# A change to a kernel

A Trainium2 kernel in raw Bass for eight cores. Each change is traced through the code before it is run; then its result is given, and at the end why.

## The inputs

From the reference program:

~~~python
D_MODEL = 1024
BATCH = 8
SEQ = 4096
DEPTH = 1
CHUNK = 64
MEM_LEN = 256
GLA_HEADS = 4
GLA_DK = D_MODEL // 2
GLA_DV = D_MODEL
GLA_HDK = GLA_DK // GLA_HEADS
GLA_HDV = GLA_DV // GLA_HEADS
GLA_GATE_RANK = 16
GLA_GATE_TEMP = 16.0
POOL_WINDOWS = (2, 4, 8, 16)
POOL_GROUPS = len(POOL_WINDOWS)
POOL_WIDTH = D_MODEL // 2
POOL_GROUP_DIM = POOL_WIDTH // POOL_GROUPS
XA_HEADS = 4
XA_HEAD_DIM = 128
XA_WIDTH = XA_HEADS * XA_HEAD_DIM
N_BRANCH = 3
D_FF = 2816
EPS = 1e-6
IN_SPLITS = (GLA_DK, GLA_DK, GLA_DV, GLA_DV, GLA_GATE_RANK, POOL_WIDTH, XA_WIDTH, N_BRANCH * D_MODEL)
IN_WIDTH = sum(IN_SPLITS)
def setup_inputs(seed: int = 0) -> dict:
    key = jax.random.key(seed)
    ks = jax.random.split(key, 32)
    L = DEPTH
    def dense(k, shape, fan_in):
        return jax.random.normal(k, shape, jnp.float32) * (fan_in ** -0.5)
    def gain(k, n):
        return 1.0 + 0.02 * jax.random.normal(k, (L, n), jnp.float32)
    return {
        "x": jax.random.normal(ks[0], (BATCH, SEQ, D_MODEL), jnp.float32),
        "mem": jax.random.normal(ks[1], (BATCH, MEM_LEN, D_MODEL), jnp.float32),
        "ffn1_pre_g": gain(ks[2], D_MODEL),
        "ffn1_w_in": dense(ks[3], (L, D_MODEL, 2 * D_FF), D_MODEL),
        "ffn1_w_out": dense(ks[4], (L, D_FF, D_MODEL), D_FF),
        "ffn1_post_g": gain(ks[5], D_MODEL),
        "mix_pre_g": gain(ks[6], D_MODEL),
        "w_in": dense(ks[7], (L, D_MODEL, IN_WIDTH), D_MODEL),
        "w_fu": dense(ks[8], (L, GLA_GATE_RANK, GLA_DK), GLA_GATE_RANK),
        "b_f": 0.1 * jax.random.normal(ks[9], (L, GLA_DK), jnp.float32),
        "gla_norm_g": gain(ks[10], GLA_DV),
        "w_pool": dense(ks[11], (L, POOL_GROUPS, POOL_GROUP_DIM, POOL_GROUP_DIM), POOL_GROUP_DIM),
        "pool_scale": gain(ks[12], POOL_WIDTH),
        "mem_norm_g": gain(ks[13], D_MODEL),
        "w_mem_kv": dense(ks[14], (L, D_MODEL, 2 * XA_WIDTH), D_MODEL),
        "w_up_gla": dense(ks[15], (L, GLA_DV, D_MODEL), GLA_DV),
        "w_up_pool": dense(ks[16], (L, POOL_WIDTH, D_MODEL), POOL_WIDTH),
        "w_up_xattn": dense(ks[17], (L, XA_WIDTH, D_MODEL), XA_WIDTH),
        "w_o": dense(ks[18], (L, D_MODEL, D_MODEL), D_MODEL),
        "mix_post_g": gain(ks[19], D_MODEL),
        "ffn2_pre_g": gain(ks[20], D_MODEL),
        "ffn2_w_in": dense(ks[21], (L, D_MODEL, 2 * D_FF), D_MODEL),
        "ffn2_w_out": dense(ks[22], (L, D_FF, D_MODEL), D_FF),
        "ffn2_post_g": gain(ks[23], D_MODEL),
        "final_g": gain(ks[24], D_MODEL),
    }
~~~

## The kernel

This version passes the check below. Parts that the changes do not touch are left out, as marked.

~~~python
import numpy as np
from contextlib import ExitStack
import concourse.bass as bass
import concourse.mybir as mybir
from concourse.bass_utils import run_bass_kernel_spmd
F32 = mybir.dt.float32
BF16 = mybir.dt.bfloat16
AF = mybir.ActivationFunctionType
ALU = mybir.AluOpType
AX = mybir.AxisListType
D = 1024
S_LEN = 4096
T = 1024
U = 512
NT = S_LEN // T
NB = U // 128
DFF = 2816
FC = DFF // 128
MEM = 256
INW = 7184
EPS = 1e-6
NSLOT = 5
# ... lines 23 to 25 left out
NX = 12
# ... lines 27 to 33 left out
    def tick(self, *name):
        self.n += 1
        if name:
            self[name if len(name) > 1 else name[0]] = self.n
        return 1
# ... lines 39 to 74 left out
def emit(nc, P, A, V, ntiles):
    def din(name, shape):
        return nc.dram_tensor(name, shape, F32, kind="ExternalInput").ap()
    x = din("x", [S_LEN, D])
    mem = din("mem", [MEM, D])
    W = {
        "w1_in": din("ffn1_w_in", [D, 2 * DFF]), "w1_out": din("ffn1_w_out", [DFF, D]),
        "w2_in": din("ffn2_w_in", [D, 2 * DFF]), "w2_out": din("ffn2_w_out", [DFF, D]),
# ... lines 83 to 89 stand in the diff
    W["up_pool"] = din("w_up_pool", [512, D])
    W["up_xattn"] = din("w_up_xattn", [512, D])
    W["w_o"] = din("w_o", [D, D])
    gains = {n: din(n, [D]) for n in ("ffn1_pre_g", "ffn1_post_g", "mix_pre_g", "mix_post_g",
                                      "ffn2_pre_g", "ffn2_post_g", "final_g", "mem_norm_g")}
    gng_d = din("gng", [128, 8])
# ... lines 96 to 101 stand in the diff
        def sb(name, shape, dt):
            return es.enter_context(nc.sbuf_tensor(name, shape, dt))
        def sem(name):
            return es.enter_context(nc.semaphore(name))
        xres = sb("xres", [128, NX, D], F32)
# ... lines 107 to 116 stand in the diff
        ssx = sb("ssx", [128, 3, NB], F32)
        rsp = sb("rsp", [128, NB], F32)
# ... lines 119 to 122 left out
        mask = sb("mask", [128, U], BF16)
        gng = sb("gng_t", [128, 8], F32)
# ... lines 125 to 136 stand in the diff
        den = sb("den", [128, 2, 4], F32)
        rden = sb("rden", [128, 2, 4], F32)
        uT2 = sb("uT", [128, FC * T], BF16)
        uT = uT2[:].rearrange("p (j t) -> p j t", j=FC)
        lo = [0]
        def part(n):
            a = uT2[:, lo[0]:lo[0] + n]
            lo[0] += n
            return a
        oreg = part(8192)
# ... lines 147 to 153 stand in the diff
        qT = part(2048).rearrange("p (h t) -> p h t", h=4)
        kreg = part(4096)
        kt = kreg[:, 0:2048].rearrange("p (b d) -> p b d", b=4)
# ... lines 157 to 171 left out
        osq = hbuf[:].rearrange("p b (j t) -> p b j t", j=8)
# ... lines 173 to 175 left out
        psb = [es.enter_context(nc.psum_tensor(f"ps{i}", [128, 512], F32)) for i in range(8)]
        def psum16(i):
            return psb[i][:].bitcast(BF16)
        pe_done = sem("pe_done")
        act_done = sem("act_done")
        dve_done = sem("dve_done")
        const_in = sem("const_in")
        ident_in = sem("ident_in")
        wpool_in = sem("wpool_in")
# ... lines 185 to 193 left out
        def kept_at(slab):
            if slab[0] == "up_xattn" or slab[0] == "w_in" and slab[3] >= 4112 + 2048:
# ... lines 196 to 201 stand in the diff
        for i, slab in enumerate(plan):
            if slab[0] != "kv":
# ... lines 204 to 209 stand in the diff
            return gain_in[n % NG], 16 * (n // NG + 1)
# ... lines 211 to 218 left out
        def xslot(u, b):
            return (u * NB + b) % NX
# ... lines 221 to 234 left out
        def out_bank(stage, n, b):
            if stage == "mix":
                return (4 + 4 * n + b) % 8
            return (bank_base(stage, 0) + 4 - 4 * n + b) % 8
        def sync_program(sp):
            def load_gain(n):
                if n >= NG:
                    sp.wait_ge(dve_done, V["gain used", n - NG])
                i = n % NG
                sp.dma_start(out=gbuf[:, i, :], in_=gains[gplan[n]].partition_broadcast(128)).then_inc(gain_in[i], 16)
            def load_x(n):
                s = n % NX
                if n >= NX:
                    sp.wait_ge(*y_fill((n - NX) // NB, (n - NX) % NB))
                sp.dma_start(out=xres[:, s, :], in_=x[n * 128:(n + 1) * 128, :]).then_inc(x_in[s], 16)
# ... lines 250 to 254 left out
            def keep_weights(upto):
                while stored[0] < min(upto, len(plan)):
                    i = stored[0]
                    stored[0] += 1
                    slab = plan[i]
                    if slab not in kept or kept[slab][1] != i:
                        continue
                    c = kept[slab][0]
                    _, k0, nk, c0, nc_ = slab
                    if c >= NSTORE:
                        sp.wait_ge(w_kept[c % NSTORE], 16 * (c // NSTORE))
                    sp.wait_ge(*slot_fill(i))
# ... lines 267 to 282 stand in the diff
            load_gain(1)
            first = 0
            for m in range(ntiles):
# ... lines 286 to 290 left out
                if m == 0:
                    for n in (8, 9, 10, 11):
# ... lines 293 to 298 stand in the diff
                first += ffn[0]
                keep_weights(first + 12)
# ... lines 301 to 305 left out
                if m + 1 < ntiles:
                    load_gain(gain_no(m, "pre1_next"))
                first += ffn[1]
# ... lines 309 to 314 stand in the diff
                            load_x(n0 + b - 1 + NX)
                    if n0 + 3 + NX < nblocks:
                        load_x(n0 + 3 + NX)
            for n in range(max(0, nblocks - NX), nblocks):
                sp.wait_ge(*y_fill(n // NB, n % NB))
            for c in range(max(0, len(kept) - NSTORE), len(kept)):
                sp.wait_ge(w_kept[c % NSTORE], 16 * (c // NSTORE + 1))
        def pool_program(pool):
            for i, slab in enumerate(plan):
# ... lines 324 to 331 left out
                if i <= i_first:
                    src = W[name][k0 * 128:(k0 + nk) * 128, c0:c0 + nc_].rearrange("(k p) n -> p k n", p=128)
                else:
                    pool.wait_ge(w_kept[c % NSTORE], 16 * (c // NSTORE + 1))
                    src = wscr[c, :, 0:nk * nc_].rearrange("p (k n) -> p k n", k=nk)
# ... lines 337 to 343 stand in the diff
            def next_slab():
                i = slab[0]
                slab[0] += 1
                return wring[:, i % NSLOT], i
            def mm(out, lhsT, rhs, start, stop):
                return pe.matmul(out, lhsT=lhsT, rhs=rhs, start=start, stop=stop)
# ... lines 350 to 374 left out
            def hidden(m, f):
# ... lines 376 to 389 left out
                for i, (h, g, j) in enumerate(chunks[f]):
# ... lines 391 to 423 left out
                    if kv and i in (8, 9):
                        pe.wait_ge(act_done, A["hT", st, u1, i - 6])
                        transposes("mem", 0, i - 8, i - 2)
                    if kv and h == 1 and g in (2, 3) and jj == 3:
                        slab[0] = ib + 1
                        if g == 2:
                            keys(6)
# ... lines 431 to 438 stand in the diff
                        pe.wait_ge(*slot_fill(i))
# ... lines 440 to 464 left out
            def ffn_out(m, f):
# ... lines 466 to 488 left out
                def between_b(n, s, b):
                    if not more:
                        return
                    if n == 0 and s == 2 and b in (1, 3):
                        for b2 in (b - 1, b):
# ... lines 494 to 500 stand in the diff
                pv = ("ffn1", 2 * m + 1) if h == 0 else ("mix", 2 * m)
                nx = ("mix", 2 * m + 1) if h == 0 else ("ffn2", 2 * m)
                bk = [psb[(4 + i) % 8] for i in range(8)]
                def project(bank, wr, jj, name, *key):
                    for k in range(8):
                        mk = mm(bk[bank][:], wr[:, k, jj * 128:(jj + 1) * 128], hT[:, k, c0:c0 + U], k == 0, k == 7)
                    mk.then_inc(pe_done, P.tick(name, u, *key))
                def project_t(bank, wr, b, name, *key):
                    for k in range(8):
                        mk = mm(bk[bank][:], hT[:, k, c0 + b * 128:c0 + (b + 1) * 128], wr[:, k, 0:512], k == 0, k == 7)
                    mk.then_inc(pe_done, P.tick(name, u, *key))
# ... lines 512 to 515 left out
                for b in range(NB):
# ... lines 517 to 526 stand in the diff
                for hh in range(4):
                    prev_freed(1 + hh)
# ... lines 529 to 535 stand in the diff
                forget(0, 0)
                pe.wait_ge(*slot_fill(iq))
# ... lines 538 to 567 left out
                def read_memory(b, bank):
                    pe.wait_ge(act_done, A["PT", u, b])
                    for hh in range(4):
                        for mc in range(2):
                            mk = mm(bk[bank][:, hh * 128:(hh + 1) * 128], Vt[:, mc, hh * 128:(hh + 1) * 128],
                                    PT[:, 2 * hh + mc, :], mc == 0, mc == 1)
                    mk.then_inc(pe_done, P.tick("av", u, b))
                def after(*key):
                    pe.wait_ge(act_done, A[key])
# ... lines 577 to 633 left out
                after("v", u, 3, 0)
                project_t(4, wv, 2, "v", 2, 1)
# ... lines 636 to 652 stand in the diff
                def gate_out(c):
                    if c % 4 == 0:
                        wg[0], ig[0] = next_slab()
                        pe.wait_ge(*slot_fill(ig[0]))
                    if c == 0:
                        pe.wait_ge(dve_done, V["kT", u, 1])
                    elif c == 1:
                        after("kt", u)
                    else:
                        after("sg", u, c - 2)
                    project(4 + c % 2, wg[0], c % 4, "g", c)
                    P["slab used", ig[0]] = P.n
                def update(c):
                    p0 = 64 * (c % 2)
                    for hh in range(4):
                        if hh % 2 == 0:
                            if c >= 2:
                                pe.wait_ge(dve_done, V["st32", u, c - 2, hh + 1])
                            elif c == 0 and hh:
                                after("pm", u, 0)
                            elif c == 1:
                                after("pm", u, (1, 3)[hh // 2])
                        mk = mm(bk[2 * (c % 2) + hh // 2][:, (hh % 2) * 256:(hh % 2 + 1) * 256],
                                kt[p0:p0 + 64, c // 2, hh * 128:(hh + 1) * 128],
                                v_tm[p0:p0 + 64, c // 2, hh * 256:(hh + 1) * 256], True, True)
                        if hh % 2:
                            mk.then_inc(pe_done, P.tick("U", u, c, hh // 2))
# ... lines 680 to 700 left out
                after("av", u, 3)
                pool_map(3, 3)
# ... lines 703 to 712 stand in the diff
                for jg in range(2):
                    for i in (1, 2, 0):
                        src, nk = ups[i]
                        wrg, ig = next_slab()
                        wru, iu = next_slab()
                        for jj in range(4):
# ... lines 719 to 744 left out
                            mk.then_inc(pe_done, P.tick("y", u, n))
                            P["slab used", iu] = P.n
                            if n == 0:
                                for hh in range(4):
                                    if hh < 2:
                                        after("sg", u, 6 + hh)
                                    else:
                                        pe.wait_ge(dve_done, V["oT", u, 9 - hh])
                                    if hh == 0:
                                        after("osq", u, 7)
                                    for e in range(2):
                                        mk = mm(bk[4 + hh][:].rearrange("p (b t) -> p b t", b=4), ones_bf[:],
                                                osq[:, :, 2 * hh + e, :], e == 0, e == 1)
                                    mk.then_inc(pe_done, P.tick("oss", u, hh))
# ... lines 759 to 774 left out
        def act_program(act):
# ... lines 776 to 781 left out
            def dumped():
                if last_dump[0]:
                    act.wait_ge(act_done, last_dump[0])
            def square_out(stage, u, n, b):
                act.wait_ge(pe_done, P["out", stage, u, n, b])
                dumped()
                act.activation(out=dump[:, 0:512], in_=psb[out_bank(stage, n, b)][:], func=AF.Square,
                               accum_out=ssp[:, n, b:b + 1]).then_inc(act_done, A.tick("ssp", stage, u, n, b))
# ... lines 790 to 796 stand in the diff
                q = 4.0 if stage != "mix" else 1.0
                act.wait_ge(dve_done, V["ssq", stage, u])
                act.activation(out=rsp[:], in_=ssq[:], func=AF.Ln, scale=q / D, bias=q * EPS).then_inc(
                    act_done, A.tick("lnp", stage, u))
                act.wait_ge(act_done, A["lnp", stage, u])
                act.activation(out=rsp[:], in_=rsp[:], func=AF.Exp, scale=-0.5).then_inc(act_done, A.tick("rsp", stage, u))
            def rstd_x(stage, u, b0, b1, col):
                act.wait_ge(act_done, A["ssx", stage, u, b1 - 1])
                act.activation(out=rsx[:, col, b0:b1], in_=ssx[:, col, b0:b1], func=AF.Ln, scale=1.0 / D, bias=EPS).then_inc(
                    act_done, A.tick("lnx", stage, u, b0))
                act.wait_ge(act_done, A["lnx", stage, u, b0])
                act.activation(out=rsx[:, col, b0:b1], in_=rsx[:, col, b0:b1], func=AF.Exp, scale=-0.5).then_inc(
                    act_done, A.tick("rsx", stage, u, b0))
                for b in range(b0, b1):
                    A["rsx of", stage, u, b] = A.n
# ... lines 812 to 826 left out
            def hidden(m, f):
# ... lines 828 to 839 left out
                for i in range(len(chunks[f])):
                    silu(f, m, i)
                    if kv:
                        if i == 0:
                            for b in range(NB):
                                pre(st, u1, b)
                            rstd_x(st, u1, 0, 4, 0)
                        if i == 5:
# ... lines 848 to 854 stand in the diff
                        if i in (8, 9):
# ... lines 856 to 881 left out
            def ffn_out(m, f):
# ... lines 883 to 909 left out
                if f == 2 and more:
                    for b in range(NB):
                        pre(nxt, un + 1, b)
                    rstd_x(nxt, un + 1, 0, 4, 0)
# ... lines 914 to 923 stand in the diff
                nx, un = ("mix", 2 * m + 1) if h == 0 else ("ffn2", 2 * m)
                cn = U if h == 0 else 0
                bk = [psb[(4 + i) % 8] for i in range(8)]
                def evac(out, bank, name, *key, func=AF.Copy, scale=1.0):
                    act.wait_ge(pe_done, P[(name, u) + key])
                    act.activation(out=out, in_=bk[bank][:], func=func, scale=scale).then_inc(
# ... lines 930 to 936 stand in the diff
                        act_done, A.tick("sp", u, b))
# ... lines 938 to 960 left out
                def pooled(g, bank):
                    if g == 0:
# ... lines 963 to 971 stand in the diff
                    pre(nx, un, hh)
                rstd_x(nx, un, 0, 4, 0)
# ... lines 974 to 1020 left out
                act.wait_ge(pe_done, P["kt", u, 0])
                act.activation(out=kt[:, 0:2, :].rearrange("p b d -> p (b d)"), in_=psum16((4 + 5) % 8), func=AF.Copy).then_inc(
                    act_done, A.tick("kt", u))
                for g, bank in enumerate((1, 2, 6, 3)):
                    evac(mixedT[:, g, :], bank, "pm", g, func=AF.Identity, scale=psc[:, g:g + 1])
# ... lines 1026 to 1031 stand in the diff
                                       func=AF.Copy).then_inc(act_done, A.tick("st16", u, c, h2))
                def silu_g(c):
                    act.wait_ge(pe_done, P["g", u, c])
                    act.activation(out=sgT[:, c, :], in_=bk[4 + c % 2][:], func=AF.Silu).then_inc(
# ... lines 1036 to 1053 left out
                for n in range(24):
# ... lines 1055 to 1057 left out
                    act.activation(out=sigt[:, n % 2, :], in_=bk[2 * (n % 4)][:], func=AF.Sigmoid).then_inc(
                        act_done, A.tick("sig", u, n))
# ... lines 1060 to 1072 stand in the diff
                hidden(m, 1)
                ffn_out(m, 1)
# ... lines 1075 to 1078 left out
        def dve_program(dve):
# ... lines 1080 to 1088 left out
            def take_out(stage, u, n, b):
# ... lines 1090 to 1093 left out
                dve.tensor_tensor(out=ybuf[:, b, n * 512:(n + 1) * 512], in0=psb[out_bank(stage, n, b)][:],
                                  in1=gbuf[:, gain % NG, n * 512:(n + 1) * 512], op=ALU.mult).then_inc(
                    dve_done, V.tick("y", stage, u, n, b))
                V["gain used", gain] = V.n
            def sum_squares(stage, u):
# ... lines 1099 to 1107 stand in the diff
            def final(u, b):
                gain = gain_no(u // 2, "final")
# ... lines 1110 to 1117 left out
            def mem_norm():
                dve.wait_ge(*gain_fill(1))
                dve.wait_ge(act_done, A["rsx", "mem", 0, 0])
                for b in range(2):
                    dve.wait_ge(pe_done, P["tr", "ffn1", 1, b])
                    dve.scalar_tensor_tensor(out=hbuf[:, b, :], in0=xres[:, 8 + b, :], scalar=rsx[:, 2, b:b + 1],
# ... lines 1124 to 1129 stand in the diff
                base = bank_base(st, m)
                kv = m == 0 and f == 1
# ... lines 1132 to 1138 left out
                for i, (h, g, j) in enumerate(chunks[f]):
                    dve.wait_ge(pe_done, P["hid b", f, m, i])
                    dve.wait_ge(act_done, A["sa", f, m, i])
                    dve.tensor_tensor(out=uT[:, j, h * U:(h + 1) * U], in0=satmp[:, i % 2, :],
                                      in1=psb[(base + 2 * (i % 3) + 1) % 8][:], op=ALU.mult).then_inc(
                        dve_done, V.tick("u", f, m, i))
                    if kv:
                        if i == 0:
                            for b in range(NB):
# ... lines 1148 to 1153 stand in the diff
                        post(pv, up, 3)
                    if f == 2 and i in (2, 3):
# ... lines 1156 to 1160 left out
            def ffn_out(m, f):
# ... lines 1162 to 1181 left out
                    take_out(st, u1, 0, b)
                if f == 2 and more:
# ... lines 1184 to 1195 stand in the diff
                pv, up = ("ffn1", 2 * m + 1) if h == 0 else ("mix", 2 * m)
                nx, un = ("mix", 2 * m + 1) if h == 0 else ("ffn2", 2 * m)
# ... lines 1198 to 1209 stand in the diff
                        dve.tensor_reduce(out=nmax[:, b % 2, 2 * i:2 * i + 2],
                                          in_=bk[bank][:].rearrange("p (h n) -> p h n", h=2), axis=AX.X, op=ALU.max,
# ... lines 1212 to 1221 left out
                def pool(g):
# ... lines 1223 to 1236 left out
                    dve.scalar_tensor_tensor(out=mixedT[:, g, :], in0=src[:, 16:n], scalar=0.5 ** (g + 1),
                                             in1=pT_ext[:, g, 16:n], op0=ALU.mult, op1=ALU.subtract).then_inc(
                        dve_done, V.tick("mixed", u, g))
                    if u == 0:
# ... lines 1241 to 1247 stand in the diff
                        dve.tensor_tensor(out=mixedT[:, g, 0:16], in0=headf[:], in1=pT_ext[:, g, 16:32],
                                          op=ALU.subtract).then_inc(dve_done, V.tick("head", g))
                        V["mixed", u, g] = V.n
                def scan(hh):
                    dve.wait_ge(dve_done, V["la", u, hh])
                    dve.tensor_tensor_scan(out=la[:, hh, ::-1], data0=mask[:, ::-1], data1=la[:, hh, ::-1], initial=0.0,
                                           op0=ALU.mult, op1=ALU.add).then_inc(dve_done, V.tick("scan", u, hh))
                def keys(hh, bank):
                    dve.wait_ge(act_done, A["mult", u, hh])
                    dve.memset(la[:, hh, 63:U:64], 1.0).then_inc(dve_done, V.tick("ends", u, hh))
                    dve.wait_ge(pe_done, P["k", u, hh])
                    dve.wait_ge(dve_done, V["ends", u, hh])
                    dve.tensor_tensor(out=kT[:, hh, :], in0=bk[bank][:], in1=la[:, hh, :], op=ALU.mult).then_inc(
                        dve_done, V.tick("kT", u, hh))
# ... lines 1262 to 1272 stand in the diff
                forget_in(0)
                dve.wait_ge(dve_done, V["post", pv, up, 3])
# ... lines 1275 to 1377 left out
                for b in range(NB):
                    take_out("mix", u, 0, b)
            def take_o(u, c, bk):
                dve.wait_ge(pe_done, P["O", u, c])
                dve.tensor_copy(out=oT[:, :, c * 64:(c + 1) * 64],
                                in_=bk[7 - c % 2][:].rearrange("p (j t) -> p j t", j=8)).then_inc(
                    dve_done, V.tick("oT", u, c))
            dve.memset(ones_bf[:], 1.0).then_inc(dve_done, V.tick())
            dve.memset(mask[:], 1.0).then_inc(dve_done, V.tick("mask"))
            dve.wait_ge(dve_done, V["mask"])
            dve.memset(mask[:, 63:U:64], 0.0).then_inc(dve_done, V.tick())
# ... lines 1389 to 1425 left out
def _consts():
    ident = np.eye(128, dtype=np.float32)
    invc = np.zeros((4, 16), np.float32)
# ... lines 1429 to 1449 stand in the diff
        m[n] = f(inputs[n][0])
# ... lines 1451 to 1457 left out
~~~

## The check

Each version is built for the chip and then run in the instruction-level simulator with its race detector on. The run must end, and the outputs must be finite and agree with the reference within bounds. A version can fail by a data race, a semaphore race, a deadlock, NaN or inf, wrong values, a read of memory that it has not written, or a refusal by the build. The simulator fills memory that was never written with NaN and refuses most reads of bytes that still belong to an earlier tile.

## Change 1, to the kernel above

~~~diff
--- before.py
+++ after.py
@@ -83,7 +83,7 @@
         "w_in": din("w_in", [D, INW]),
     }
     w_fu = din("w_fu", [16, 512])
-    b_f = din("b_f", [1, 512])
+    b_f = din("b_f", [128, 4])
     w_pool = din("w_pool", [4, 128, 128])
     W["kv"] = din("w_mem_kv", [D, D])
     W["up_gla"] = din("w_up_gla", [D, D])
@@ -96,6 +96,7 @@
     psc_d = din("psc", [128, 4])
     c_ident = din("c_ident", [128, 128])
     c_invc = din("c_invc", [64])
+    c_sel = din("c_sel", [128, 3])
     y = nc.dram_tensor("y", [S_LEN, D], F32, kind="ExternalOutput").ap()
     wscr = nc.dram_tensor("wscr", [NSCR, 128, 8 * 512], BF16, kind="Internal").ap()
     with ExitStack() as es:
@@ -107,10 +108,9 @@
         gbuf = sb("gbuf", [128, NG, D], F32)
         hT = sb("hT", [128, 8, T], BF16)
         wring = sb("wring", [128, NSLOT, 8, 512], BF16)
-        wflow = sb("wflow", [128, 8, 16], BF16)
+        wflow = sb("wflow", [128, 8, 128], BF16)
         hbuf = sb("hbuf", [128, 4, D], BF16)
         ybuf = sb("ybuf", [128, 4, D], F32)
-        dump = sb("dump", [128, D], BF16)
         satmp = sb("satmp", [128, 2, U], F32)
         ssp = sb("ssp", [128, 2, NB], F32)
         ssq = sb("ssq", [128, NB], F32)
@@ -125,12 +125,14 @@
         psc = sb("psc_t", [128, 4], F32)
         invc = sb("invc", [128, 4, 16], F32)
         wpool = sb("wpool", [128, 4, 128], BF16)
-        wfu_aug = sb("wfu_aug", [128, 512], F32)
+        wfs = sb("wfs", [128, 512], BF16)
+        nbf = sb("nbf", [128, 4], F32)
         KT = sb("KT", [128, 4, MEM], BF16)
         Vt = sb("Vt", [128, 2, 512], BF16)
         state32 = sb("state32", [128, 4, 256], F32)
         state16 = sb("state16", [128, 2, 4, 256], BF16)
         dec = sb("dec", [128, 4, 8], F32)
+        dump = state16[:, 0, :, :].rearrange("p h v -> p (h v)")
         headf = sb("headf", [128, 16], F32)
         hist = sb("hist", [128, 4, 16], F32)
         nmax = sb("nmax", [128, 2, 4], F32)
@@ -147,7 +149,8 @@
         oT = oreg.bitcast(F32).rearrange("p (j t) -> p j t", j=8)
         la = oreg[:, 0:4096].bitcast(F32).rearrange("p (h t) -> p h t", h=4)
         Pexp = oreg[:, 4096:6144].bitcast(F32).rearrange("p (h n) -> p h n", h=4)
-        flow_aug = oreg[:, 4096:5120].bitcast(F32)
+        flow_s = oreg[:, 4096:4608]
+        flow_r = oreg[:, 4608:5632].bitcast(F32)
         Pn = oreg[:, 6144:7168].rearrange("p (h n) -> p h n", h=4)
         PT = oreg[:, 7168:8192].rearrange("p (c t) -> p c t", c=8)
         mergedT = oreg[:, 0:4096].rearrange("p (j t) -> p j t", j=8)
@@ -196,6 +199,8 @@
                 return 1
             if slab[0] == "up_gla" or slab[0] == "w_in" and 4112 <= slab[3] < 4112 + 1024:
                 return 2
+            if slab[0] == "w1_in" and slab[3] % DFF < 12 * 128 or slab[0] == "w2_in" and slab[3] % DFF < 4 * 128:
+                return 1
             return 0
         kept = {}
         used = {}
@@ -204,6 +209,11 @@
                 if used.get(slab, 0) == kept_at(slab):
                     kept[slab] = (len(kept), i)
                 used[slab] = used.get(slab, 0) + 1
+        w_f32, w_rest = xres[:, 10, 0:512], xres[:, 10, 512:1024]
+        w_parts = [xres[:, 11, 256 * i:256 * (i + 1)].bitcast(BF16) for i in range(3)]
+        w_sel = xres[:, 11, 768:771]
+        w_low = xres[:, 11, 776:840].bitcast(BF16).rearrange("p (k n) -> p k n", k=8)
+        consts = 16 * 13
         def slot_fill(i):
             return w_in_slot[i % NSLOT], 16 * (i // NSLOT + 1)
         def gain_fill(n):
@@ -267,16 +277,19 @@
                     sp.dma_start(out=wscr[c, :, 0:nk * nc_].rearrange("p (k n) -> p k n", k=nk),
                                  in_=wring[:, i % NSLOT, 0:nk, 0:nc_]).then_inc(w_kept[c % NSTORE], 16)
             sp.dma_start(out=identf, in_=c_ident).then_inc(ident_in, 16)
-            for b in range(NB):
+            load_x(0)
+            load_gain(0)
+            for b in range(1, NB):
                 load_x(b)
-            load_gain(0)
             sp.wait_ge(*slot_fill(1))
             for b in range(NB, 2 * NB):
                 load_x(b)
             for dst, src in ((gng[:], gng_d), (psc[:], psc_d),
                              (invc[:].rearrange("p g t -> p (g t)"), c_invc.partition_broadcast(128)),
-                             (wfu_aug[0:16, :], w_fu), (wfu_aug[16:17, :], b_f)):
+                             (nbf[:], b_f), (w_sel, c_sel)):
                 sp.dma_start(out=dst, in_=src).then_inc(const_in, 16)
+            for g in range(8):
+                sp.dma_start(out=w_f32[16 * g:16 * (g + 1), :], in_=w_fu).then_inc(const_in, 16)
             keep_weights(4)
             for b in range(2):
                 sp.dma_start(out=xres[:, 8 + b, :], in_=mem[b * 128:(b + 1) * 128, :]).then_inc(x_in[8 + b], 16)
@@ -293,6 +306,8 @@
                         if n < nblocks:
                             if n < 10:
                                 sp.wait_ge(dve_done, V["hb", "mem", 0, n - 8])
+                            else:
+                                sp.wait_ge(dve_done, V["wfs"])
                             load_x(n)
                 load_gain(gain_no(m, "pre_mix"))
                 load_gain(gain_no(m, "post_mix"))
@@ -309,6 +324,8 @@
                 keep_weights(first)
                 for h in range(2):
                     n0 = (2 * m + h) * NB
+                    if h == 1:
+                        keep_weights(first + 4)
                     for b in range(NB):
                         store_y(n0 + b)
                         if b and n0 + b - 1 + NX < nblocks:
@@ -337,7 +354,7 @@
                 pool.dma_start(out=dst, in_=src).then_inc(w_in_slot[i % NSLOT], 16)
                 if i == 9:
                     pool.dma_start(out=wpool[:], in_=w_pool.rearrange("g c d -> c g d")).then_inc(wpool_in, 16)
-                    pool.dma_start(out=wflow[:], in_=W["w_in"][:, 3072:3088].rearrange("(k p) n -> p k n", p=128)).then_inc(
+                    pool.dma_start(out=w_low, in_=W["w_in"][:, 3072:3088].rearrange("(k p) n -> p k n", p=128)).then_inc(
                         wpool_in, 16)
         def pe_program(pe):
             slab = [0]
@@ -431,8 +448,21 @@
                         else:
                             values(6)
                 slab[0] = no[len(no) - 1][1] + 1
-            def out_proj(stage, u, src, nkc, col0, first_free, second_free, between):
-                for n in range(2):
+            def out_last(stage, u, src, nkc, col0, second_free):
+                slabs = [next_slab() for k0 in range(0, nkc, 8)]
+                for b in range(NB):
+                    second_free(b)
+                    for k in range(nkc):
+                        wr, i = slabs[k // 8]
+                        if b == 0 and k % 8 == 0:
+                            pe.wait_ge(*slot_fill(i))
+                        m = mm(psb[out_bank(stage, 1, b)][:], src[:, k, col0 + b * 128:col0 + (b + 1) * 128],
+                               wr[:, k % 8, 0:512], k == 0, k == nkc - 1)
+                    m.then_inc(pe_done, P.tick("out", stage, u, 1, b))
+                for wr, i in slabs:
+                    P["slab used", i] = P.n
+            def out_proj(stage, u, src, nkc, col0, first_free, second_free, between, halves=2):
+                for n in range(halves):
                     for k0 in range(0, nkc, 8):
                         nk = min(8, nkc - k0)
                         wr, i = next_slab()
@@ -494,7 +524,9 @@
                             pe.wait_ge(dve_done, V["y", st, u0, 1, b2])
                             transposes(nxt[0], nxt[1], b2, out_bank(st, 1, b2))
                 out_proj(st, u0, uT, FC, 0, free_a0, free_a1, lambda n, s, b: None)
-                out_proj(st, u1, uT, FC, U, free_b0, free_b1, between_b)
+                out_proj(st, u1, uT, FC, U, free_b0, free_b1, between_b, 2 if more else 1)
+                if not more:
+                    out_last(st, u1, uT, FC, U, free_b1)
             def mixer(m, h):
                 u = 2 * m + h
                 c0 = h * U
@@ -517,10 +549,10 @@
                     pe.wait_ge(act_done, A["hT", "mix", u, b])
                 if u == 0:
                     pe.wait_ge(wpool_in, 32)
-                    pe.wait_ge(const_in, 16 * 5)
+                    pe.wait_ge(dve_done, V["wfs"])
                 prev_freed(0)
                 for k in range(8):
-                    mk = mm(bk[0][0:16, :], wflow[:, k, :], hT[:, k, c0:c0 + U], k == 0, k == 7)
+                    mk = mm(bk[0][:], wflow[:, k, :], hT[:, k, c0:c0 + U], k == 0, k == 7)
                 mk.then_inc(pe_done, P.tick("flow", u))
                 wr, i = next_slab()
                 pe.wait_ge(*slot_fill(i))
@@ -529,7 +561,7 @@
                     project(1 + hh, wr, hh, "xq", hh)
                 P["slab used", i] = P.n
                 def forget(hh, bank):
-                    mm(bk[bank][:], wfu_aug[0:17, hh * 128:(hh + 1) * 128], flow_aug[0:17, :], True, True).then_inc(
+                    mm(bk[bank][:], wfs[:, hh * 128:(hh + 1) * 128], flow_s, True, True).then_inc(
                         pe_done, P.tick("f", u, hh))
                 wq, iq = next_slab()
                 pe.wait_ge(dve_done, V["flow", u])
@@ -636,17 +668,17 @@
                 after("v", u, 0, 1)
                 project_t(7, wv, 3, "v", 3, 1)
                 P["slab used", iv] = P.n
-                read_memory(2, 1)
                 wk, ik = next_slab()
                 pe.wait_ge(*slot_fill(ik))
                 after("v", u, 1, 1)
                 project(5, wk, 0, "k", 0)
+                read_memory(2, 1)
                 probs_t(3, 2)
                 after("v", u, 2, 1)
                 project(4, wk, 1, "k", 1)
-                read_memory(3, 3)
                 after("v", u, 3, 1)
                 project(7, wk, 2, "k", 2)
+                read_memory(3, 3)
                 project(0, wk, 3, "k", 3)
                 P["slab used", ik] = P.n
                 wg, ig = [None], [None]
@@ -703,10 +735,14 @@
                 after("kt", u)
                 update(0)
                 for c in range(7):
-                    if c == 3:
-                        pe.wait_ge(dve_done, V["kt", u])
-                    update(c + 1)
-                    gate_out(c + 1)
+                    if c == 0:
+                        gate_out(1)
+                        update(1)
+                    else:
+                        if c == 3:
+                            pe.wait_ge(dve_done, V["kt", u])
+                        update(c + 1)
+                        gate_out(c + 1)
                     read_state(c)
                 ups = {1: (mixedT, 4), 2: (xqT, 4), 0: (ogT, 8)}
                 n = 0
@@ -790,7 +826,7 @@
                 last_dump[0] = A.n
             def square_x(stage, u, b, col):
                 dumped()
-                act.activation(out=dump[:], in_=xres[:, xslot(u, b), :], func=AF.Square,
+                act.activation(out=dump, in_=xres[:, xslot(u, b), :], func=AF.Square,
                                accum_out=ssx[:, col, b:b + 1]).then_inc(act_done, A.tick("ssx", stage, u, b))
                 last_dump[0] = A.n
             def rstd_post(stage, u):
@@ -848,7 +884,7 @@
                             for b in range(2):
                                 act.wait_ge(x_in[8 + b], 16)
                                 dumped()
-                                act.activation(out=dump[:], in_=xres[:, 8 + b, :], func=AF.Square,
+                                act.activation(out=dump, in_=xres[:, 8 + b, :], func=AF.Square,
                                                accum_out=ssx[:, 2, b:b + 1]).then_inc(act_done, A.tick("ssx", "mem", 0, b))
                                 last_dump[0] = A.n
                             rstd_x("mem", 0, 0, 2, 2)
@@ -914,10 +950,16 @@
                 if f == 2 and not more:
                     for b in range(NB):
                         square_out(st, u1, 1, b)
-                    rstd_post(st, u1)
-                    for b in range(NB):
+                        if b == 0:
+                            act.wait_ge(dve_done, V["ssq", st, u1])
+                        act.wait_ge(act_done, A["ssp", st, u1, 1, b])
+                        act.activation(out=rsp[:, b:b + 1], in_=ssp[:, 1, b:b + 1], func=AF.Ln, scale=4.0 / D,
+                                       bias=ssq[:, b:b + 1]).then_inc(act_done, A.tick("lnp", st, u1, b))
+                        act.wait_ge(act_done, A["lnp", st, u1, b])
+                        act.activation(out=rsp[:, b:b + 1], in_=rsp[:, b:b + 1], func=AF.Exp, scale=-0.5).then_inc(
+                            act_done, A.tick("rsp", st, u1, b))
                         final_square(u1, b)
-                    rstd_x("final", u1, 0, 4, 1)
+                        rstd_x("final", u1, b, b + 1, 1)
             def mixer(m, h):
                 u = 2 * m + h
                 pv, up = ("ffn1", 2 * m + 1) if h == 0 else ("mix", 2 * m)
@@ -930,7 +972,7 @@
                         act_done, A.tick(name, u, *key))
                 def forget(b):
                     act.wait_ge(dve_done, V["fm", u, b])
-                    act.activation(out=la[:, b, :], in_=la[:, b, :], func=AF.Exp, scale=-1.0).then_inc(
+                    act.activation(out=la[:, b, :], in_=la[:, b, :], func=AF.Exp).then_inc(
                         act_done, A.tick("ef", u, b))
                     act.wait_ge(act_done, A["ef", u, b])
                     act.activation(out=la[:, b, :], in_=la[:, b, :], func=AF.Ln, bias=1.0).then_inc(
@@ -963,9 +1005,11 @@
                         act.wait_ge(dve_done, V["history in", u])
                     evac(pT_ext[:, g, 16:16 + U], bank, "p", g)
                 if u == 0:
-                    act.wait_ge(const_in, 16 * 5)
+                    act.wait_ge(const_in, consts)
                 for b in range(NB):
                     square_out(pv, up, 1, b)
+                act.wait_ge(pe_done, P["flow", u])
+                act.activation(out=flow_s, in_=bk[0][:], func=AF.Copy).then_inc(act_done, A.tick("flow", u))
                 rstd_post(pv, up)
                 for hh in range(4):
                     evac(xqT[:, hh, :], 1 + hh, "xq", hh, func=AF.Identity, scale=QS)
@@ -1026,6 +1070,8 @@
                 def state_copy(c):
                     if c >= 2:
                         act.wait_ge(pe_done, P["O", u, c - 2])
+                    elif c == 0:
+                        dumped()
                     for h2 in range(2):
                         act.wait_ge(dve_done, V["st32", u, c, 2 * h2 + 1])
                         act.activation(out=state16[:, c % 2, 2 * h2:2 * h2 + 2, :], in_=state32[:, 2 * h2:2 * h2 + 2, :],
@@ -1060,13 +1106,17 @@
                 for b in range(NB):
                     square_out("mix", u, 0, b)
             def square_o(u, c):
-                act.wait_ge(dve_done, V["oT", u, c])
-                act.activation(out=osq[:, c // 2, :, (c % 2) * 64:(c % 2) * 64 + 64],
-                               in_=oT[:, :, c * 64:(c + 1) * 64], func=AF.Square).then_inc(
+                if c < 7:
+                    act.wait_ge(dve_done, V["oT", u, c])
+                    src = oT[:, :, c * 64:(c + 1) * 64]
+                else:
+                    act.wait_ge(pe_done, P["O", u, c])
+                    src = psb[(4 + 7 - c % 2) % 8][:].rearrange("p (j t) -> p j t", j=8)
+                act.activation(out=osq[:, c // 2, :, (c % 2) * 64:(c % 2) * 64 + 64], in_=src, func=AF.Square).then_inc(
                     act_done, A.tick("osq", u, c))
             for b in range(NB):
                 pre("ffn1", 0, b)
-            rstd_x("ffn1", 0, 0, 4, 0)
+                rstd_x("ffn1", 0, b, b + 1, 0)
             for b in range(NB):
                 evac_hT("ffn1", 0, b, b, hT, 0)
             for m in range(ntiles):
@@ -1099,9 +1149,9 @@
                 dve.wait_ge(act_done, A["ssp", stage, u, 1, 3])
                 dve.tensor_tensor(out=ssq[:], in0=ssp[:, 0, :], in1=ssp[:, 1, :], op=ALU.add).then_inc(
                     dve_done, V.tick("ssq", stage, u))
-            def post(stage, u, b):
+            def post(stage, u, b, alone=False):
                 s = xslot(u, b)
-                dve.wait_ge(act_done, A["rsp", stage, u])
+                dve.wait_ge(act_done, A["rsp", stage, u, b] if alone else A["rsp", stage, u])
                 dve.wait_ge(dve_done, V["y", stage, u, 1, b])
                 dve.scalar_tensor_tensor(out=xres[:, s, :], in0=ybuf[:, b, :], scalar=rsp[:, b:b + 1], in1=xres[:, s, :],
                                          op0=ALU.mult, op1=ALU.add).then_inc(dve_done, V.tick("post", stage, u, b))
@@ -1124,6 +1174,32 @@
                                              in1=gbuf[:, 1, :], op0=ALU.mult, op1=ALU.mult).then_inc(
                         dve_done, V.tick("hb", "mem", 0, b))
                 V["gain used", 1] = V.n
+            def split_forget():
+                dve.wait_ge(const_in, consts)
+                dve.wait_ge(wpool_in, 32)
+                dve.tensor_copy(out=wflow[:].rearrange("p k (g n) -> p k g n", g=8),
+                                in_=w_low.unsqueeze(2).to_broadcast([128, 8, 8, 16])).then_inc(dve_done, V.tick("wflow"))
+                dve.tensor_scalar(out=w_parts[0], in0=w_f32, scalar1=-1.0, scalar2=None, op0=ALU.mult).then_inc(
+                    dve_done, V.tick("w part", 0))
+                dve.wait_ge(dve_done, V["w part", 0])
+                dve.scalar_tensor_tensor(out=w_rest, in0=w_f32, scalar=-1.0, in1=w_parts[0], op0=ALU.mult,
+                                         op1=ALU.subtract).then_inc(dve_done, V.tick("w rest", 0))
+                for i in (1, 2):
+                    dve.wait_ge(dve_done, V["w rest", i - 1])
+                    dve.tensor_copy(out=w_parts[i], in_=w_rest).then_inc(dve_done, V.tick("w part", i))
+                    dve.wait_ge(dve_done, V["w part", i])
+                    if i == 1:
+                        dve.tensor_tensor(out=w_rest, in0=w_rest, in1=w_parts[1], op=ALU.subtract).then_inc(
+                            dve_done, V.tick("w rest", 1))
+                dve.tensor_scalar(out=nbf[:], in0=nbf[:], scalar1=-1.0, scalar2=None, op0=ALU.mult).then_inc(
+                    dve_done, V.tick("nbf"))
+                dve.tensor_scalar(out=wfs[:], in0=w_parts[0], scalar1=w_sel[:, 0:1], scalar2=None, op0=ALU.mult).then_inc(
+                    dve_done, V.tick("w placed", 0))
+                for i in (1, 2):
+                    dve.wait_ge(dve_done, V["w placed", i - 1])
+                    dve.scalar_tensor_tensor(out=wfs[:], in0=w_parts[i], scalar=w_sel[:, i:i + 1], in1=wfs[:], op0=ALU.mult,
+                                             op1=ALU.add).then_inc(dve_done, V.tick("w placed", i))
+                V["wfs"] = V.n
             def hidden(m, f):
                 st = f"ffn{f}"
                 u1 = 2 * m + 1
@@ -1148,6 +1224,8 @@
                                 norm_pre(st, u1, b)
                         if i == 6:
                             mem_norm()
+                        if i == 20:
+                            split_forget()
                         continue
                     if i == 0:
                         post(pv, up, 2)
@@ -1184,12 +1262,12 @@
                     for b in range(NB):
                         norm_pre(nxt, un + 1, b)
                 if not more:
+                    dve.wait_ge(act_done, A["ssp", st, u1, 0, 3])
+                    dve.tensor_scalar(out=ssq[:], in0=ssp[:, 0, :], scalar1=4.0 / D, scalar2=4.0 * EPS, op0=ALU.mult,
+                                      op1=ALU.add).then_inc(dve_done, V.tick("ssq", st, u1))
                     for b in range(NB):
                         take_out(st, u1, 1, b)
-                    sum_squares(st, u1)
-                    for b in range(NB):
-                        post(st, u1, b)
-                    for b in range(NB):
+                        post(st, u1, b, True)
                         final(u1, b)
             def mixer(m, h):
                 u = 2 * m + h
@@ -1198,12 +1276,12 @@
                 bk = [psb[(4 + i) % 8] for i in range(8)]
                 def forget_in(b):
                     dve.wait_ge(pe_done, P["f", u, b])
-                    dve.tensor_scalar(out=la[:, b, :], in0=bk[(0, 5)[b % 2]][:], scalar1=-30.0, scalar2=None,
-                                      op0=ALU.max).then_inc(dve_done, V.tick("fm", u, b))
+                    dve.tensor_scalar(out=la[:, b, :], in0=bk[(0, 5)[b % 2]][:], scalar1=nbf[:, b:b + 1],
+                                      scalar2=30.0, op0=ALU.add, op1=ALU.min).then_inc(dve_done, V.tick("fm", u, b))
                 def forget_out(b):
                     dve.wait_ge(act_done, A["sp", u, b])
-                    dve.scalar_tensor_tensor(out=la[:, b, :], in0=bk[(0, 5)[b % 2]][:], scalar=-1.0, in1=la[:, b, :],
-                                             op0=ALU.mult, op1=ALU.max).then_inc(dve_done, V.tick("la", u, b))
+                    dve.scalar_tensor_tensor(out=la[:, b, :], in0=bk[(0, 5)[b % 2]][:], scalar=nbf[:, b:b + 1],
+                                             in1=la[:, b, :], op0=ALU.add, op1=ALU.max).then_inc(dve_done, V.tick("la", u, b))
                 def largest(b, b0, b1):
                     dve.wait_ge(pe_done, P["s", u, b])
                     for i, bank in enumerate((b0, b1)):
@@ -1241,7 +1319,7 @@
                         if g:
                             dve.wait_ge(dve_done, V["head", g - 1])
                         else:
-                            dve.wait_ge(const_in, 16 * 5)
+                            dve.wait_ge(const_in, consts)
                         dve.tensor_tensor(out=headf[:], in0=src[:, 16:32], in1=invc[:, g, :], op=ALU.mult).then_inc(
                             dve_done, V.tick("head part", g))
                         dve.wait_ge(dve_done, V["head part", g])
@@ -1262,11 +1340,15 @@
                 for b in range(NB):
                     take_out(pv, up, 1, b)
                 sum_squares(pv, up)
-                dve.memset(flow_aug[0:32, :], 1.0).then_inc(dve_done, V.tick("ones", u))
+                dve.wait_ge(act_done, A["flow", u])
+                dve.tensor_tensor(out=flow_r[64:128, :], in0=bk[0][64:128, :], in1=flow_s[64:128, :],
+                                  op=ALU.subtract).then_inc(dve_done, V.tick("flow rest", u))
+                dve.wait_ge(dve_done, V["flow rest", u])
+                dve.tensor_copy(out=flow_s[64:128, :], in_=flow_r[64:128, :]).then_inc(dve_done, V.tick("flow part", u))
+                dve.wait_ge(dve_done, V["flow part", u])
+                dve.tensor_tensor(out=flow_s[96:128, :], in0=flow_r[96:128, :], in1=flow_s[96:128, :],
+                                  op=ALU.subtract).then_inc(dve_done, V.tick("flow", u))
                 post(pv, up, 0)
-                dve.wait_ge(dve_done, V["ones", u])
-                dve.wait_ge(pe_done, P["flow", u])
-                dve.tensor_copy(out=flow_aug[0:16, :], in_=bk[0][0:16, :]).then_inc(dve_done, V.tick("flow", u))
                 post(pv, up, 1)
                 post(pv, up, 2)
                 post(pv, up, 3)
@@ -1429,21 +1511,25 @@
     for g in range(4):
         w = 2 ** (g + 1)
         invc[g] = 1.0 / np.minimum(np.arange(1, 17), w)
-    return ident, invc.reshape(64)
+    sel = np.zeros((8, 16, 3), np.float32)
+    for g, part in enumerate((0, 1, 2, None, 0, 1, 0, 1)):
+        if part is not None:
+            sel[g, :, part] = 1.0
+    return ident, invc.reshape(64), sel.reshape(128, 3)
 def make_in_map(inputs, bidx):
     f = lambda a: np.ascontiguousarray(np.asarray(a, dtype=np.float32))
-    ident, invc = _consts()
+    ident, invc, sel = _consts()
     m = {
         "x": f(inputs["x"][bidx]), "mem": f(inputs["mem"][bidx]),
         "ffn1_w_in": f(inputs["ffn1_w_in"][0]), "ffn1_w_out": f(inputs["ffn1_w_out"][0]),
         "ffn2_w_in": f(inputs["ffn2_w_in"][0]), "ffn2_w_out": f(inputs["ffn2_w_out"][0]),
-        "w_in": f(inputs["w_in"][0]), "w_fu": f(inputs["w_fu"][0]), "b_f": f(inputs["b_f"][0]).reshape(1, 512),
+        "w_in": f(inputs["w_in"][0]), "w_fu": f(inputs["w_fu"][0]), "b_f": f(np.asarray(inputs["b_f"][0]).reshape(4, 128).T),
         "w_pool": f(inputs["w_pool"][0]), "w_mem_kv": f(inputs["w_mem_kv"][0]),
         "w_up_gla": f(inputs["w_up_gla"][0]), "w_up_pool": f(inputs["w_up_pool"][0]),
         "w_up_xattn": f(inputs["w_up_xattn"][0]), "w_o": f(inputs["w_o"][0]),
         "gng": f(np.asarray(inputs["gla_norm_g"][0]).reshape(8, 128).T),
         "psc": f(np.asarray(inputs["pool_scale"][0]).reshape(4, 128).T),
-        "c_ident": ident, "c_invc": invc,
+        "c_ident": ident, "c_invc": invc, "c_sel": sel,
     }
     for n in ("ffn1_pre_g", "ffn1_post_g", "mix_pre_g", "mix_post_g", "ffn2_pre_g", "ffn2_post_g", "final_g",
               "mem_norm_g"):
~~~

### Trace

1. The hunks in order.
   - `b_f` becomes [128,4]; a new input `c_sel` is [128,3].
   - `wflow` grows to [128,8,128]. `dump` becomes a view of `state16[:, 0]`. `wfu_aug` gives way to `wfs` and `nbf`.
   - `flow_s` and `flow_r` lie in `oreg` 4096:5632.
   - `kept_at` delays some w1_in and w2_in slabs by one tile.
   - Scratch views go into `xres` slots 10 and 11; `consts = 16 * 13`.
   - SP: load order, eight `w_fu` copies, a wait on `V["wfs"]`, and `keep_weights(first + 4)`.
   - Pool loads `w_low`.
   - PE: `out_last`, M=128 flow, bf16 `forget`, and moved `read_memory` and `gate_out`.
   - ACT: per-block tail, a flow copy, a `dumped()` before `state_copy(0)`, `square_o` 7 from PSUM, and a per-block first rstd.
   - DVE: `split_forget`, the flow split, the sign of the forget gate, and a per-block tail.
   - Host: `sel` and the `b_f` layout.

2. Space and views. Per partition, `dump` frees 2048 bytes and `wfu_aug` 2048. `wflow` adds 1792, `wfs` 1024 and `nbf` 16, so the total falls. `state16[:, 0]` holds 4*256 = 1024 bf16, which is the old `dump`. `w_parts` end at column 768, `w_sel` at 771, and `w_low` takes 776:840, which is 64 fp32 = 128 bf16 = 8*16. None overlap.

3. `dump` over `state16` slot 0. Can a square destroy a state still being read? `state_copy(0)` now calls `dumped()`, so the last square has finished before its write. Slot 0 is last written at c=6 and read by PE for `O`. The next squares are `square_out("mix", u, 0, b)`, which wait on a later `pe_done` tick than `O`. Matmuls complete in program order, so the reads are over. The early `pre(nx, un, hh)` squares precede the state copies in the printed mixer order.

4. Constants. There are five DMAs in the tuple loop and eight of `w_f32`: 13, so 208, equal to `consts`. The printed ACT and DVE waits ask for the total, and PE waits on `V["wfs"]`, which follows DVE's wait on `consts`. `wpool_in` still reaches 32 with two DMAs. The fp32-to-bf16 cast into `w_low` is issued from Pool, where the Trainium skill's DMA page places casts. Every byte of `w_f32`, `w_sel` and `w_low` has a writer before its read.

5. Does `load_x(10)` overwrite scratch? SP waits `V["wfs"]`, the last tick of `split_forget`, before loading slots 10 and 11. The chain of waits on "w part", "w rest" and "w placed" orders every same-engine read after its write. The two tensor inputs start at partition 0.

6. Can SP and DVE lock? DVE issues chunk 20's `u`, then waits `wpool_in` 32. Pool issues those DMAs after slab 9, whose slot held slab 4 (9-5). If slabs run in pairs per group with kv after group 2, slab 4 is group 2 and is finished by chunk 23 at the latest. PE needs bank pair 23%3 = 2, freed by `u` 20, already issued; chunks 21 and 22 need `u` 18 and 19. PE can therefore reach 23 with DVE waiting. The definition of `chunks` is left out, so this rests on that order. SP is held at the same point. `kept_at` delays columns below 12*128, which is groups 0 to 3, so no slab up to 5 needs a store in tile 0.

7. `keep_weights(first + 4)` at h == 1. It waits for four slabs of the next tile, whose slots come free as PE uses ffn2's last output slabs. The printed lines show no dependency of those matmuls on the h == 1 stores. On the last tile `min(upto, len(plan))` ends the loop. A slab kept on its second use is read from `W` while `i <= i_first`.

8. The flow split. ACT copies `bk[0]` into all 128 partitions of `flow_s` after the four `square_out` waits, so PE has finished with `uT` (h=0) or with the mixer that used `oT` (h=1). DVE waits `A["flow", u]` before reading `bk[0][64:128]`, ordering the two readers. Its second and third steps wait "flow rest" and "flow part"; the last has both SBUF inputs at partition 96. PE waits `V["flow", u]` before it reuses bank 0. No cycle appears: ACT makes "flow" before `rstd_post`, and DVE makes `ssq` before waiting "flow".

9. Arithmetic. Groups 0-2 multiply the high part by weight parts 0, 1, 2; groups 4 and 5 the middle part by 0, 1; groups 6 and 7 the low part by 0, 1. Group 3 is multiplied by zero. The sum is the negated projection at near-fp32 precision. With `nbf = -b`, la = min(-z, 30), then Exp and Ln(1 + .), then max(-z, .). That equals the old softplus(-z), signs included. `reshape(4, 128).T` puts head hh in column hh, matching `nbf[:, b:b + 1]`.

10. PE order. `gate_out(1)` waits `kt`, produced before; `update(1)` waits "pm" 1 and 3, older ACT work. The moved `read_memory` calls now follow waits on v(1,1) and v(3,1). Those v projections precede them on PE in both versions; ACT's evacuation order there is left out.

11. `square_o` at c=7 reads `psb[(4 + 6) % 8]` = `psb[2]`, the bank `take_o(u, 7)` reads as `bk[6]`. ACT and DVE each wait only `P["O", u, 7]`. Both are reads, so no bytes can change. PE writes `bk[6]` at hh = 2 after "osq" 7 and `V["oT", u, 7]`, so reuse is safe. The Trainium skill's PSUM page counts simultaneous ScalarE and VectorE reads of one bank and quadrant as a collision on the chip. In the printed lines nothing separates the two reads. The call sites are left out. This stays an open risk: values are equal either way, and it fails only if the race detector counts two reads.

12. The tail. `out_last` takes three slabs for 22 k-chunks, waits each at b == 0, and fits five slots. `ssq` = 4/D*ssp0 + 4*EPS, then Ln(4/D*ssp1 + ssq), equals the old sum. ACT's `rsp` b comes before `post(b)`, which comes before `final_square(b)`; DVE's `take_out(b)` needs only out b. No cycle. `rstd_x` per block records "rsx of"; the wait inside `final` is left out.

13. Ranking. The riskiest new access is `square_o` 7 beside `take_o` 7. PE's "osq" 7 and "oT" waits close the write hazard but not the pair of reads. Next is the DVE wait at chunk 20, closed by `u` 20 preceding it under the likely chunk order. No printed line gives a wrong value, an unwritten read or an unordered write. The forecast is a pass, with the bank shared by two readers as the main doubt.

Verdict before the run: it passes the check (chance of passing: 60 in 100).

### Result

The version failed with a data race.

~~~text
PsumBankConflict: PSUM bank conflict (core 0): DVE READ(ps2) and the earlier Activation READ(ps2) both use PSUM bank 2, partitions 0-31, and nothing orders them: the earlier instruction is Activation instruction #217 and engine DVE is only synchronized with Activation instructions through #215.
Prior Instruction I-2048 : ACT Activation out=[dt.bfloat16@hbuf_set+3136:[[4096, 128], [128, 8], [1, 64]]] in=[dt.float32@ps2_set:[[512, 128], [1, 512]], 0, 1, 0] func=ActivationFunctionType.Square  update:S[act_done]++1
Current Instruction I-6780 : DVE TensorCopy out=[dt.float32@uT_set+448:[[11264, 128], [512, 8], [1, 64]]] in=[dt.float32@ps2_set:[[512, 128], [1, 512]]]  update:S[dve_done]++1
~~~

## Trying a fix

Step 11 found it: Activation #217 is `square_o` at c=7, the DVE TensorCopy is `take_o` 7, both reading ps2. DVE is synchronized only through #215. A DVE wait on "osq" 7 orders them and keeps the square independent of the copy.

~~~diff
--- before.py
+++ after.py
@@ -1462,4 +1462,6 @@
             def take_o(u, c, bk):
                 dve.wait_ge(pe_done, P["O", u, c])
+                if c == 7:
+                    dve.wait_ge(act_done, A["osq", u, c])
                 dve.tensor_copy(out=oT[:, :, c * 64:(c + 1) * 64],
                                 in_=bk[7 - c % 2][:].rearrange("p (j t) -> p j t", j=8)).then_inc(
~~~

The copy out of ps2 now follows the square in every mixer unit, and no tick or space changes. The new risk is a deadlock if ACT needs the copy, or later DVE work, before `square_o` 7. The message places ACT's read earlier, and that square waits only for "O" 7, so a cycle is unlikely. A second fault hidden in the later tiles or the tail remains the larger doubt. Chance of passing: 77 in 100.

The patched version passed the check.

The run confirms that the wait orders the two reads without a deadlock; the patched version was not run on a chip. The patch cures the fault and adds no more order than the rule needs. It keeps the Square off `oT`, and gives up only the overlap of the Square with DVE's chunk 7 copy, which now comes second. That no cycle arises rested on left-out call sites.

## Why change 1 failed

The deciding rule is on the PSUM page of the Trainium skill: two engines on one bank and quadrant at the same time collide, reads against reads included. Before the change `square_o` waited for `V["oT", u, c]` and read only `oT` in SBUF, so ACT did not touch the bank there.

A chip would be exposed as well: the page measured ScalarE-read with VectorE-read raising `PSUM_COLLISION`, with colliding readers mostly getting wrong data.

The trace in hindsight. Step 11 computed the bank, said that ACT and DVE "each wait only `P["O", u, 7]`" and cited the collision rule, yet ruled "Both are reads, so no bytes can change" and "values are equal either way". The page it cited says otherwise: colliding reads return wrong data, so equal values cannot be assumed.

It also left open whether the detector counts two reads; the message shows that it does. Step 13 then ranked the finding as the main doubt and still forecast a pass. The patched version passes with one more wait at that pair.

Step 9's account of the parts agrees with the code. Step 12's "`take_out(b)` needs only out b" does not fit the rule: `square_out` reads the same bank and waits for no DVE copy of it, so for the patched version to pass, `take_out` likely waits for ACT's Square in its lines that are left out.

To carry over. When a change moves a ScalarE read from an SBUF copy to the PSUM bank that VectorE is copying out, look for a wait, or a chain of waits, that orders the two reads: two engines reading one bank and quadrant at the same time conflict just as a read and a write do.
